# A change to a kernel

A Trainium2 kernel in Tile. Each change is traced through the code before it is run; then its result is given, and at the end why.

## The inputs

From the reference program:

~~~python
D_MODEL = 1024
BATCH = 1
SEQ = 512
DEPTH = 2
PLE_DIM = 256
N_MIXERS = 2
N_FOX_LAYERS = (DEPTH + 1) // 2
N_DIL_LAYERS = DEPTH // 2
FOX_HEADS = 16
FOX_HEAD_DIM = D_MODEL // FOX_HEADS
FOX_WIDTH = FOX_HEADS * FOX_HEAD_DIM
FOX_IN = 4 * FOX_WIDTH + FOX_HEADS
QUERY_BLOCK = 128
FORGET_BIAS_CENTER = 2.0
DIL_PATTERN = ((128, 1), (512, 4), (2048, 16))
DIL_GROUPS = len(DIL_PATTERN)
DIL_HEADS_PER_GROUP = 8
DIL_HEAD_DIM = D_MODEL // DIL_HEADS_PER_GROUP
DIL_HEADS = DIL_GROUPS * DIL_HEADS_PER_GROUP
DIL_QKV = DIL_HEADS * DIL_HEAD_DIM
DIL_WIDTH = DIL_HEADS_PER_GROUP * DIL_HEAD_DIM
DIL_IN = 3 * DIL_QKV + DIL_WIDTH
ALIBI_MAX_EXP = 8.0
RMS_EPS = 1e-6
kernel_name = "fox_dilated_hybrid_trunk"
_drawn_inputs = setup_inputs
def setup_inputs(seed: int = 0) -> dict:
    key = jax.random.key(seed)
    ks = jax.random.split(key, 14)
    f32 = jnp.float32
    nrm = lambda k, shape, fan_in: jax.random.normal(k, shape, f32) * fan_in ** -0.5
    return {
        "x": jax.random.normal(ks[0], (BATCH, SEQ, D_MODEL), f32),
        "p": jax.random.normal(ks[1], (DEPTH, BATCH, SEQ, PLE_DIM), f32),
        "fox_norm": 1.0 + 0.02 * jax.random.normal(ks[2], (N_FOX_LAYERS, D_MODEL), f32),
        "fox_w_in": nrm(ks[3], (N_FOX_LAYERS, D_MODEL, FOX_IN), D_MODEL),
        "fox_b_f": FORGET_BIAS_CENTER + 0.5 * jax.random.normal(ks[4], (N_FOX_LAYERS, FOX_HEADS), f32),
        "fox_w_out": nrm(ks[5], (N_FOX_LAYERS, FOX_WIDTH, D_MODEL), FOX_WIDTH),
        "dil_norm": 1.0 + 0.02 * jax.random.normal(ks[6], (N_DIL_LAYERS, D_MODEL), f32),
        "dil_w_in": nrm(ks[7], (N_DIL_LAYERS, D_MODEL, DIL_IN), D_MODEL),
        "dil_w_out": nrm(ks[8], (N_DIL_LAYERS, DIL_WIDTH, D_MODEL), DIL_WIDTH),
        "ple_w_up": nrm(ks[9], (DEPTH, PLE_DIM, D_MODEL), PLE_DIM),
        "ple_w_gate": nrm(ks[10], (DEPTH, D_MODEL, D_MODEL), D_MODEL),
        "final_norm": 1.0 + 0.02 * jax.random.normal(ks[11], (D_MODEL,), f32),
    }
def setup_inputs(seed=0):
    import zlib
    import numpy as np
    out = dict(_drawn_inputs(seed))
    spreads = {}
    factors = {'fox_norm': 7.237, 'dil_norm': 8.0, 'final_norm': 2.831}
    for name, (base, spread) in spreads.items():
        noise = np.random.default_rng([zlib.crc32(name.encode()), seed]).standard_normal(out[name].shape)
        drawn = base * np.exp(spread * noise) if base else spread * noise
        out[name] = __import__('jax').numpy.asarray(drawn.astype(out[name].dtype))
    for name, factor in factors.items():
        out[name] = (out[name] * factor).astype(out[name].dtype)
    return out
~~~

## The kernel

This version passes the check below. Parts that the changes do not touch are left out, as marked.

~~~python
from collections import deque
from contextlib import ExitStack
import concourse.bass as bass
import concourse.tile as tile
from concourse import mybir
from concourse._compat import with_exitstack
F32 = mybir.dt.float32
F32R = mybir.dt.float32r
I32 = mybir.dt.int32
AF = mybir.ActivationFunctionType
OP = mybir.AluOpType
PS = bass.MemoryType.PSUM
P, T, D, KT, NB = 128, 512, 1024, 8, 4
# ... lines 14 to 16 left out
def f32(ap):
    return ap.bitcast(F32)
@with_exitstack
def trunk_kernel(ctx, tc, x, p, fox_norm, fox_w_in, fox_b_f, fox_w_out, dil_norm, dil_w_in,
                 dil_w_out, ple_w_up, ple_w_gate, final_norm, out):
    nc = tc.nc
    PE, ACT, DVE, POOL, SP = nc.tensor, nc.scalar, nc.vector, nc.gpsimd, nc.sync
# ... lines 24 to 30 stand in the diff
        return f"{s}_{uid[0]}"
# ... lines 32 to 38 stand in the diff
        def add(self, w, k0, nk, c0, cw, pad=0):
            self.items.append((w, k0, nk, c0, cw, pad))
            return len(self.items) - 1
        def _load(self, i):
            w, k0, nk, c0, cw, pad = self.items[i]
            t = base.tile([P, nk, pad or cw], F32, tag="wraw", bufs=self.RAW, name=nm("wraw"))
            if pad:
                POOL.memset(t, 0.0)
            src = w[k0 * P:(k0 + nk) * P, c0:c0 + cw].rearrange("(k p) c -> p k c", p=P)
            SP.dma_start(t[:, :, :cw], src)
            self.raw[i] = t
        def _split(self, i):
            t = self.raw.pop(i)
            hi = base.tile(list(t.shape), F32R, tag="whi", bufs=self.SPLIT, name=nm("whi"))
            lo = base.tile(list(t.shape), F32R, tag="wlo", bufs=self.SPLIT, name=nm("wlo"))
            ACT.activation(hi, t, AF.Copy)
            DVE.tensor_tensor(lo, t, f32(hi), OP.subtract)
            self.parts[i] = (hi, lo)
        def prefetch(self, n):
            while self.nd < min(n, len(self.items)):
                self._load(self.nd)
                self.nd += 1
        def get(self, i):
            assert i == self.nu, (i, self.nu)
            self.nu += 1
            e = i + 1 + self.EARLY
            while self.ns < min(e, len(self.items)):
                self.prefetch(self.ns + 1)
                self._split(self.ns)
                self.ns += 1
            self.prefetch(i + 1 + self.AHEAD)
            return self.parts.pop(i)
    ws = Stream()
    fw, dw = fox_w_in[0], dil_w_in[0]
    def tok_granules(w, c0, nk=KT):
# ... lines 74 to 79 stand in the diff
    g_q, g_k, g_z = [], [], []
    for i in range(8):
        g_q.append(feat_granule(fw, i * P))
# ... lines 83 to 89 stand in the diff
    for hf in range(2):
        for g in range(3):
            g_dv[hf, g] = tok_granules(dw, 6144 + g * 1024 + hf * 512)
        for j in range(4 * hf, 4 * hf + 4):
            for g in range(3):
                g_dq[j, g] = feat_granule(dw, g * 1024 + j * P)
                g_dk[j, g] = feat_granule(dw, 3072 + g * 1024 + j * P)
            g_dz[j] = feat_granule(dw, 9216 + j * P)
    g_do = [tok_granules(dil_w_out[0], c * 512) for c in range(2)]
    g_g1 = [tok_granules(ple_w_gate[1], c * 512) for c in range(2)]
    class Side:
        def __init__(self):
            self.q, self.t, self.gens = deque(), 0, deque()
        def push(self, fn, lag=0):
            self.q.append((self.t + lag, fn))
        def tick(self, n=1.0):
            self.t += 1
            while self.q and self.q[0][0] <= self.t:
                self.q.popleft()[1]()
        def flush(self):
# ... lines 110 to 146 stand in the diff
        return a[:, k, :].rearrange("p (i r) -> p i r", r=4)[:, :, r]
    flip = [0]
    def feature_rows(act, granule, evac):
        wh, wl = ws.get(granule)
        t = bank(flip[0])
        flip[0] ^= 1
        for k in range(KT):
            xh, xl = act[0][:, k, :], act[1][:, k, :]
            PE.matmul(t, wh[:, k, :], xh, start=(k == 0), stop=False)
            PE.matmul(t, wh[:, k, :], xl, start=False, stop=False)
            PE.matmul(t, wl[:, k, :], xh, start=False, stop=(k == KT - 1))
            if k % 2 == 1:
                if k == KT - 1:
                    evac(t)
                yield
    def split_out(hi, lo, src):
# ... lines 163 to 170 stand in the diff
                           pattern=[[-1, P]], channel_multiplier=1)
    def act_pair(name):
        hi = base.tile([P, KT, T], F32R, tag="acthi", bufs=2, name=nm(name))
        lo = base.tile([P, KT, T], F32R, tag="actlo", bufs=2, name=nm(name))
        return hi, lo
    tb = [0]
    def transpose_to(act, k0, b, src):
        t = bank(4 + tb[0])
        tb[0] ^= 1
        for i in range(4):
            PE.transpose(t[:, i * P:(i + 1) * P], src[:, i * P:(i + 1) * P], ident)
        tv = t.rearrange("p (k n) -> p k n", k=4)
        split_out(act[0][:, k0:k0 + 4, b * P:(b + 1) * P],
                  act[1][:, k0:k0 + 4, b * P:(b + 1) * P], tv)
    def load_gain(g, pool, name):
        t = pool.tile([P, D], F32, tag="gain", bufs=1, name=nm(name))
        ACT.dma_start(t, bass.AP(tensor=g.tensor, offset=g.offset, ap=[[0, P], [1, D]]))
        return t
    def rstd_of(pool, ss):
# ... lines 190 to 195 stand in the diff
        for _ in range(3):
            DVE.scalar_tensor_tensor(t, y, xh, y, OP.mult, OP.mult)
            DVE.scalar_tensor_tensor(y, t, 1.5, y, OP.add, OP.mult)
# ... lines 199 to 218 stand in the diff
            for c in range(2):
                square_sum(sp, xs[b][:, c * 512:(c + 1) * 512], ss[:, c:c + 1])
            rstd = rstd_of(sp, ss)
# ... lines 222 to 242 stand in the diff
    POOL.affine_select(out=wide[:, 384:512], in_=wide[:, 384:512], compare_op=OP.is_ge, fill=BIG,
                       base=0, pattern=[[-1, P]], channel_multiplier=1)
    q1, q2, k1, k2 = ([fp.tile([P, T], F32R, name=f"{n}{s}") for s in "ab"]
                      for n in ("q1", "q2", "k1", "k2"))
    for s in range(2):
        o = 64 * (1 - s)
        DVE.memset(f32(q2[s])[o:o + 64], 0.0)
# ... lines 250 to 260 stand in the diff
    def f_evac(t):
        with tc.tile_pool(name="gate", bufs=1) as gp:
            u, e, w, l = (gp.tile([16, T], F32, name=nm("f")) for _ in range(4))
            ACT.activation(u, t[:16], AF.Identity, bias=bf)
            DVE.scalar_tensor_tensor(e, u, -1.0, u, OP.mult, OP.max)
            ACT.activation(e, e, AF.Exp, scale=-1.0)
            DVE.tensor_scalar(w, e, 1.0, None, OP.add)
            ACT.activation(l, w, AF.Ln)
            DVE.scalar_tensor_tensor(e, w, 1.0, e, OP.subtract, OP.subtract)
            ACT.activation(w, l, AF.Exp, scale=-1.0)
            DVE.tensor_tensor(e, e, w, OP.mult)
            DVE.tensor_tensor(l, l, e, OP.subtract)
            DVE.scalar_tensor_tensor(l, u, 0.0, l, OP.min, OP.subtract)
            DVE.tensor_tensor_scan(u, l, l, 0.0, OP.add, OP.bypass)
            ACT.activation(cc[:16], u, AF.Copy)
            DVE.tensor_tensor(cc[64:80], u, f32(cc[:16]), OP.subtract)
            ACT.preload_act_table_set("exp_and_others")
    drive(feature_rows(xnT, g_f, f_evac))
    drive(token_rows(xnT, range(4), g_v[1], blk, v_evac(1)))
    def q_evac(t):
        for s in range(2):
            a, o = 64 * s, 64 * (1 - s)
# ... lines 283 to 308 stand in the diff
            st["p"].append(pt)
            off = 0
            for b in range(NB):
                n = (b + 1) * P
                t = bank(2 + b % 2)
                nn = max(n, 256)
                PE.matmul(t[:, :nn], q1[s][:, b * P:(b + 1) * P], k1[s][:, :nn], start=True, stop=False)
                PE.matmul(t[:, :nn], q2[s][:, b * P:(b + 1) * P], k2[s][:, :nn], start=False, stop=True)
                DVE.tensor_tensor_reduce(out=pt[:, off:off + n], in0=t[:, :n], in1=wide[:, 512 - n:],
                                         scale=1.0, scalar=3e38, op0=OP.add, op1=OP.min,
# ... lines 319 to 333 stand in the diff
        for s in range(2):
            pt = st["p"][s]
            for grp in ((0,), (1,), (2, 3)):
                t = bank(4 + tb[0])
                tb[0] ^= 1
                n = 0
                for kb in grp:
                    for qb in range(kb, NB):
                        o = qb * (qb + 1) // 2 * P + kb * P
# ... lines 343 to 353 stand in the diff
                q0 = min(kb, 2) * P
# ... lines 355 to 470 stand in the diff
    POOL.affine_select(out=m0, in_=m0, compare_op=OP.is_ge, fill=BIG, base=P, pattern=[[-1, 256]],
                       channel_multiplier=1)
    POOL.affine_select(out=m0, in_=m0, compare_op=OP.is_ge, fill=BIG, base=0, pattern=[[1, 256]],
                       channel_multiplier=-1)
    POOL.iota(d1, pattern=[[-4, P]], base=0, channel_multiplier=4, allow_small_or_imprecise_dtypes=True)
    POOL.memset(m1, 0.0)
    POOL.affine_select(out=m1, in_=m1, compare_op=OP.is_ge, fill=BIG, base=0, pattern=[[-1, P]],
                       channel_multiplier=1)
    POOL.memset(m2, BIG)
    for n in range(32):
        POOL.affine_select(out=m2, in_=m2, compare_op=OP.not_equal, fill=0.0, base=-4 * n,
                           pattern=[[-1, P]], channel_multiplier=1)
    slope = lambda g, j: 2.0 ** (-8.0 * (g * 8 + j + 1) / 24)
    scale = 128 ** -0.5
    ozT2 = act_pair("ozT2")
    st_dram = {}
    def dil_scores(j, st):
        bias0 = dp.tile([P, 256], F32, tag="bias0", bufs=1, name=nm("bias0"))
        bias1 = dp.tile([P, 256], F32, tag="bias1", bufs=1, name=nm("bias1"))
        DVE.scalar_tensor_tensor(bias0, d0, slope(0, j), m0, OP.mult, OP.add)
        DVE.scalar_tensor_tensor(bias1[:, :P], d1, slope(1, j), m1, OP.mult, OP.add)
# ... lines 492 to 499 stand in the diff
            t = bank(2 + h)
            for b in (2 * h, 2 * h + 1):
                c0 = P if b == 0 else 0
                o = (b % 2) * 256
                PE.matmul(t[:, o + c0:o + 256], q[0][:, b * P:(b + 1) * P],
                          k[0][:, max(b - 1, 0) * P:(b + 1) * P], start=True, stop=True)
            for b in (2 * h, 2 * h + 1):
                c0 = P if b == 0 else 0
# ... lines 508 to 516 stand in the diff
            for r in (2 * h, 2 * h + 1):
                for g in (1, 2):
                    o = (r % 2) * 256 + (g - 1) * P
                    PE.matmul(t[:, o:o + P], q[g][:, r, :], k[g][:, r, :], start=True, stop=True)
            for r in (2 * h, 2 * h + 1):
# ... lines 522 to 551 stand in the diff
        for b in range(NB):
            c0 = P if b == 0 else 0
            DVE.tensor_scalar(p0[:, b, c0:], p0[:, b, c0:], w[:, 0, b:b + 1], None, OP.mult)
        for r in range(NB):
            DVE.tensor_scalar(p1[:, r, :], p1[:, r, :], w[:, 0, 4 + r:5 + r], None, OP.mult)
        yield
        yield
        pt0 = dp.tile([P, 8, P], F32, tag="pt0", bufs=1, name=nm("pt0"))
        pt1 = dp.tile([P, 8, P], F32, tag="pt1", bufs=1, name=nm("pt1"))
        for pp, pt, lo in ((p0, pt0, 1), (p1, pt1, 0)):
            for h in range(2):
                t = bank(4 + tb[0])
                tb[0] ^= 1
                first = lo if h == 0 else 0
                for n in range(first, 4):
                    m = 4 * h + n
                    PE.transpose(t[:, n * P:(n + 1) * P], pp[:, m // 2, (m % 2) * P:(m % 2 + 1) * P], ident)
                src = t[:, first * P:].rearrange("p (n q) -> p n q", q=P)
# ... lines 570 to 573 left out
                yield
        o0, o1 = bank(6), bank(7)
        for b in range(NB):
            cs = slice(b * P, (b + 1) * P)
            if b > 0:
                PE.matmul(o0[:, cs], v[0][:, b - 1, jc:jc + P], pt0[:, 2 * b, :], start=True, stop=False)
            PE.matmul(o0[:, cs], v[0][:, b, jc:jc + P], pt0[:, 2 * b + 1, :], start=(b == 0), stop=True)
        yield
        for r in range(NB):
            cs = slice(r * P, (r + 1) * P)
            for g in (1, 2):
                PE.matmul(o1[:, cs], v[g][:, r, jc:jc + P], pt1[:, 2 * r + g - 1, :],
                          start=(g == 1), stop=(g == 2))
        u = dp.tile([P, T], F32, tag="u", bufs=2, name=nm("u"))
        ACT.activation(u.rearrange("p (i r) -> p r i", r=4), o1.rearrange("p (r i) -> p r i", r=4), AF.Copy)
        DVE.tensor_tensor(u, o0, u, OP.add)
# ... lines 590 to 597 stand in the diff
        for g in range(3):
            def dv_evac(b, t, g=g, v=v):
                if b % 2:
# ... lines 601 to 610 stand in the diff
                for nme, gr, sc in (("q", g_dq, -scale), ("k", g_dk, 1.0)):
                    shape = [P, T] if g == 0 else [P, 4, P]
                    d = dp.tile(shape, F32, tag=f"{nme}{g}", bufs=1, name=nm(nme))
                    st[nme].append(d)
# ... lines 615 to 638 stand in the diff
def kernel(**inputs):
    import numpy as _np
    import concourse.bacc as _bacc
    import concourse.tile as _tile
    from concourse import mybir as _mybir
    from concourse.bass_utils import run_bass_kernel_spmd as _run
    nc = _bacc.Bacc("TRN2", target_bir_lowering=False, num_devices=1)
    arrays, args = {}, []
    for name in _INS:
        a = _np.ascontiguousarray(inputs[name])
        arrays[f"in_{name}_dram"] = a
        args.append(nc.dram_tensor(f"in_{name}_dram", a.shape, _mybir.dt.from_np(a.dtype), kind="ExternalInput").ap())
    for i, (shape, dtype) in enumerate(_OUTS):
        dt = _mybir.dt.from_np(_np.dtype(dtype))
        args.append(nc.dram_tensor(f"out_{i}_dram", shape, dt, kind="ExternalOutput").ap())
# ... lines 654 to 658 left out
~~~

## The check

Each version is built for the chip and then run in the instruction-level simulator with its race detector on. The run must end, and the outputs must be finite and agree with the reference within bounds. A version can fail by a data race, a semaphore race, a deadlock, NaN or inf, wrong values, a read of memory that it has not written, or a refusal by the build. The simulator fills memory that was never written with NaN and refuses most reads of bytes that still belong to an earlier tile. Tile gives a tile its slot at its first write; tiles of one tag take their slots in the order in which the code first writes them, while other ready work may be reordered; a deadlock over slots is found when the kernel is built.

## Change 1, to the kernel above

~~~diff
--- before.py
+++ after.py
@@ -24,7 +24,6 @@
     base = ctx.enter_context(tc.tile_pool(name="base", bufs=1))
     ps = ctx.enter_context(tc.tile_pool(name="ps", bufs=1, space=PS))
     dram = ctx.enter_context(tc.tile_pool(name="dram", bufs=1, space=bass.MemoryType.DRAM))
-    ctx.enter_context(tc.manual_schedule())
     uid = [0]
     def nm(s):
         uid[0] += 1
@@ -32,7 +31,7 @@
     def bank(i):
         return ps.tile([P, 512], F32, tag=f"bank{i}", bufs=1, name=nm("ps"))
     class Stream:
-        RAW, SPLIT, AHEAD, EARLY = 3, 3, 3, 1
+        RAW, SPLIT, AHEAD, EARLY = 3, 5, 3, 1
         def __init__(self):
             self.items, self.raw, self.parts = [], {}, {}
             self.nd = self.ns = self.nu = 0
@@ -74,6 +73,7 @@
         return [ws.add(w, k, 2, c0, 512) for k in range(0, nk, 2)]
     def feat_granule(w, c0):
         return ws.add(w, 0, KT, c0, P)
+    g_up0 = [ws.add(ple_w_up[0], 0, 2, c * 512, 512) for c in range(2)]
     g_v = [tok_granules(fw, 2048)]
     g_f = ws.add(fw, 0, KT, 4096, 16, pad=P)
     g_v.append(tok_granules(fw, 2560))
@@ -83,7 +83,6 @@
         g_k.append(feat_granule(fw, 1024 + i * P))
         g_z.append(feat_granule(fw, 3072 + i * P))
     g_fo = [tok_granules(fox_w_out[0], c * 512) for c in range(2)]
-    g_up0 = [ws.add(ple_w_up[0], 0, 2, c * 512, 512) for c in range(2)]
     g_g0 = [tok_granules(ple_w_gate[0], c * 512) for c in range(2)]
     g_up1 = [ws.add(ple_w_up[1], 0, 2, c * 512, 512) for c in range(2)]
     g_dv, g_dq, g_dk, g_dz = {}, {}, {}, {}
@@ -110,37 +109,51 @@
             while self.q:
                 self.q.popleft()[1]()
     side = Side()
-    def drive(main, gen=None, rate=1.0):
-        acc = 0.0
-        for _ in main:
+    chain = deque()
+    def step(n=1):
+        for _ in range(n):
+            while chain:
+                try:
+                    next(chain[0])
+                    break
+                except StopIteration:
+                    chain.popleft()
+    def drive(main, steps=1):
+        for i, _ in enumerate(main):
             side.tick()
-            if gen is not None:
-                acc += rate
-                while acc >= 1.0:
-                    acc -= 1.0
-                    next(gen, None)
-    def finish(gen):
-        for _ in gen:
-            pass
-    def token_rows(act, banks, granules, lhs, evac, group=1, nk=KT):
+            step(steps if isinstance(steps, int) else steps[i])
+    def finish():
+        while chain:
+            step()
+    def token_rows(act, banks, granules, lhs, evac, group=1, nk=KT, halves=False):
         tiles = [None] * NB
         ng = len(granules)
         for g0 in range(0, ng, group):
-            parts = [(gi, *ws.get(granules[gi])) for gi in range(g0, g0 + group)]
+            parts = {}
             for b in range(NB):
                 if tiles[b] is None:
                     tiles[b] = bank(banks[b])
-                for gi, wh, wl in parts:
-                    for kk in range(2):
-                        k = 2 * gi + kk
-                        xh, xl = lhs(act[0], k, b), lhs(act[1], k, b)
-                        first, last = k == 0, k == nk - 1
-                        PE.matmul(tiles[b], xh, wh[:, kk, :], start=first, stop=False)
-                        PE.matmul(tiles[b], xh, wl[:, kk, :], start=False, stop=False)
-                        PE.matmul(tiles[b], xl, wh[:, kk, :], start=False, stop=last)
-                if g0 + group == ng:
-                    evac(b, tiles[b])
-                yield
+                end = g0 + group >= ng
+                cols = ((0, 256), (256, 512)) if halves and b == NB - 1 and end else ((0, 512),)
+                for c0, c1 in cols:
+                    for gi in range(g0, min(g0 + group, ng)):
+                        if gi not in parts:
+                            parts[gi] = ws.get(granules[gi])
+                        wh, wl = parts[gi]
+                        o = tiles[b][:, c0:c1]
+                        for kk in range(2):
+                            k = 2 * gi + kk
+                            xh, xl = lhs(act[0], k, b), lhs(act[1], k, b)
+                            first, last = k == 0, k == nk - 1
+                            PE.matmul(o, xh, wh[:, kk, c0:c1], start=first, stop=False)
+                            PE.matmul(o, xh, wl[:, kk, c0:c1], start=False, stop=False)
+                            PE.matmul(o, xl, wh[:, kk, c0:c1], start=False, stop=last)
+                        if gi == ng - 1:
+                            if len(cols) > 1:
+                                evac(b, o, c0, c1)
+                            else:
+                                evac(b, o)
+                        yield
     def blk(a, k, b):
         return a[:, k, b * P:(b + 1) * P]
     def residue(a, k, r):
@@ -163,8 +176,6 @@
         ACT.activation(hi, src, AF.Copy)
         DVE.tensor_tensor(lo, src, f32(hi), OP.subtract)
     ident = base.tile([P, P], F32, name="ident")
-    dist = base.tile([P, 256], F32, name="dist")
-    tmp0 = base.tile([P, 256], F32, name="tmp0")
     def consts():
         POOL.memset(ident, 0.0)
         POOL.affine_select(out=ident, in_=ident, compare_op=OP.not_equal, fill=1.0, base=0,
@@ -190,6 +201,8 @@
         w = pool.tile([P, 4], F32, tag="rstd", bufs=4, name=nm("rstd"))
         ms, xh, y, t = (w[:, i:i + 1] for i in range(4))
         DVE.tensor_tensor(ms, ss[:, 0:1], ss[:, 1:2], OP.add)
+        for i in range(2, ss.shape[1]):
+            DVE.tensor_tensor(ms, ms, ss[:, i:i + 1], OP.add)
         DVE.tensor_scalar(ms, ms, 1.0 / D, EPS, OP.mult, OP.add)
         DVE.tensor_scalar(xh, ms, -0.5, None, OP.mult)
         DVE.tensor_scalar(y.bitcast(I32), ms.bitcast(I32), -0.5, 1597463007.0, OP.mult, OP.add)
@@ -199,20 +212,44 @@
         return y
     def square_sum(pool, src, acc):
         j = pool.tile([P, 512], F32, tag="junk", bufs=1, name=nm("junk"))
-        ACT.activation(j, src, AF.Square, accum_out=acc)
+        ACT.activation(j[:, :src.shape[1]], src, AF.Square, accum_out=acc)
     fox = ExitStack()
     vp = fox.enter_context(tc.tile_pool(name="foxv", bufs=1))
     xnT = act_pair("xnT")
+    up_dram = [[dram.tile([P, D], F32, name=f"up{l}_dram{b}") for b in range(NB)] for l in range(2)]
+    h_dram = [dram.tile([P, D], F32, name=f"h_dram{b}") for b in range(NB)]
+    def load_p(L, pool):
+        pin = pool.tile([P, NB, 256], F32, tag="pin", bufs=1, name=nm("pin"))
+        for b in range(NB):
+            SP.dma_start(pin[:, b, :], p[L, 0, b * P:(b + 1) * P, :])
+        return pin
+    def up_rows(L, pool, pin, granules):
+        pT = [pool.tile([P, 2, T], F32R, tag=f"pT{i}", bufs=1, name=nm("pT")) for i in range(2)]
+        for k in range(2):
+            t = bank(4 + tb[0])
+            tb[0] ^= 1
+            for b in range(NB):
+                PE.transpose(t[:, b * P:(b + 1) * P], pin[:, b, k * P:(k + 1) * P], ident)
+            split_out(pT[0][:, k, :], pT[1][:, k, :], t)
+        for c in range(2):
+            def evac(b, t):
+                u = pool.tile([P, 512], F32, tag="upo", bufs=3, name=nm("upo"))
+                ACT.activation(u, t, AF.Copy, scale=0.5)
+                SP.dma_start(up_dram[L][b][:, c * 512:(c + 1) * 512], u)
+            yield from token_rows(pT, range(4), [granules[c]], blk, evac, nk=2)
     with tc.tile_pool(name="start", bufs=1) as sp:
-        xs = []
-        for b in range(NB):
-            t = sp.tile([P, D], F32, tag="x", bufs=4, name=nm("x"))
-            ACT.dma_start(t, x[0, b * P:(b + 1) * P, :])
-            xs.append(t)
-            if b == 0:
-                gain = load_gain(fox_norm, sp, "gain")
-                ws.prefetch(2)
         consts()
+        pin = load_p(0, sp)
+        ws.prefetch(1)
+        xs = [sp.tile([P, D], F32, tag="x", bufs=4, name=nm("x")) for _ in range(NB)]
+        def load_x(b):
+            SP.dma_start(xs[b], x[0, b * P:(b + 1) * P, :])
+        load_x(0)
+        ws.prefetch(2)
+        load_x(1)
+        gain = load_gain(fox_norm, sp, "gain")
+        load_x(2)
+        load_x(3)
         ACT.preload_act_table_set("natural_log_exp_and_others")
         def start_block(b):
             ss = sp.tile([P, 2], F32, tag="ss", bufs=2, name=nm("ss"))
@@ -222,21 +259,22 @@
             xn = sp.tile([P, D], F32, tag="xn", bufs=2, name=nm("xn"))
             DVE.scalar_tensor_tensor(xn, xs[b], rstd, gain, OP.mult, OP.mult)
             for c in range(2):
-                transpose_to(xnT, 4 * c, b, xn[:, c * 512:(c + 1) * 512])
-        start_block(0)
+                side.push(lambda c=c: transpose_to(xnT, 4 * c, b, xn[:, c * 512:(c + 1) * 512]), 1)
         v_hi = vp.tile([P, NB, D], F32R, name="v_hi")
         v_lo = vp.tile([P, NB, D], F32R, name="v_lo")
         def v_evac(c):
             def f(b, t):
                 split_out(v_hi[:, b, c * 512:(c + 1) * 512], v_lo[:, b, c * 512:(c + 1) * 512], t)
             return f
-        n = 0
-        for _ in token_rows(xnT, range(4), g_v[0], blk, v_evac(0), group=2):
-            n += 1
-            if n < NB:
-                start_block(n)
-            else:
-                side.tick()
+        for n, _ in enumerate(up_rows(0, sp, pin, g_up0)):
+            side.tick()
+            if n in (4, 7):
+                start_block((n - 4) // 3)
+        side.flush()
+        for n, _ in enumerate(token_rows(xnT, range(4), g_v[0], blk, v_evac(0), group=4)):
+            side.tick()
+            if n in (1, 4):
+                start_block(2 + (n - 1) // 3)
     fp = fox.enter_context(tc.tile_pool(name="fox", bufs=1))
     wide = fp.tile([P, 512], F32, name="wide")
     DVE.memset(wide, 0.0)
@@ -250,11 +288,9 @@
         DVE.memset(f32(q2[s])[o:o + 2], 1.0)
         DVE.memset(f32(k2[s])[o:o + 64], 0.0)
     PTN = 1408
-    pth = [fp.tile([P, PTN], F32R, name=f"pth{s}") for s in range(2)]
-    ptl = [fp.tile([P, PTN], F32R, name=f"ptl{s}") for s in range(2)]
-    for s in range(2):
-        DVE.memset(f32(pth[s])[:, 1152:1280], 0.0)
-        DVE.memset(f32(ptl[s])[:, 1152:1280], 0.0)
+    pth, ptl = (fp.tile([P, PTN], F32R, name=n) for n in ("pth", "ptl"))
+    DVE.memset(f32(pth)[:, 1152:1280], 0.0)
+    DVE.memset(f32(ptl)[:, 1152:1280], 0.0)
     bf = fp.tile([16, 1], F32, name="bf")
     ACT.dma_start(bf, fox_b_f.rearrange("o h -> h o"))
     cc = fp.tile([P, T], F32R, name="cc")
@@ -283,26 +319,29 @@
             ACT.activation(q1[s][a:a + 64], t[a:a + 64], AF.Copy, scale=-0.125)
             DVE.scalar_tensor_tensor(q1[s][o:o + 64], t[a:a + 64], -0.125, f32(q1[s])[a:a + 64],
                                      OP.mult, OP.subtract)
-            DVE.tensor_copy(q2[s][a:a + 64], f32(q1[s])[a:a + 64])
-    def k_evac(i):
+            ACT.activation(q2[s][a:a + 64], t[a:a + 64], AF.Copy, scale=-0.125)
+    def c_rows(i):
+        for s in range(2):
+            o = 64 * (1 - s)
+            POOL.dma_start(k2[s][o:o + 2], cc.rearrange("(s p) n -> s p n", s=2)[:, 2 * i + s, :])
+    def k_evac(t):
+        for s in range(2):
+            a, o = 64 * s, 64 * (1 - s)
+            ACT.activation(k1[s][a:a + 64], t[a:a + 64], AF.Copy)
+            DVE.tensor_tensor(k2[s][a:a + 64], t[a:a + 64], f32(k1[s])[a:a + 64], OP.subtract)
+            ACT.activation(k1[s][o:o + 64], t[a:a + 64], AF.Copy)
+    def silu2_evac(dst):
         def f(t):
-            for s in range(2):
-                a, o = 64 * s, 64 * (1 - s)
-                POOL.dma_start(k2[s][o:o + 2],
-                               cc.rearrange("(s p) n -> s p n", s=2)[:, 2 * i + s, :])
-                ACT.activation(k1[s][a:a + 64], t[a:a + 64], AF.Copy)
-                DVE.tensor_tensor(k2[s][a:a + 64], t[a:a + 64], f32(k1[s])[a:a + 64], OP.subtract)
-                DVE.tensor_copy(k1[s][o:o + 64], f32(k1[s])[a:a + 64])
-        return f
-    def silu2_evac(pool, dst):
-        def f(t):
-            th = pool.tile([P, T], F32, tag="th", bufs=1, name=nm("th"))
-            ACT.activation(th, t, AF.Tanh, scale=0.5)
-            DVE.scalar_tensor_tensor(dst, th, 1.0, t, OP.add, OP.mult)
+            ACT.activation(dst, t, AF.Tanh, scale=0.5)
+            DVE.scalar_tensor_tensor(dst, dst, 1.0, t, OP.add, OP.mult)
         return f
     ozT = act_pair("ozT")
     def fox_scores(st):
-        st["p"], st["l"] = [], []
+        st["p"] = []
+        late = deque()
+        def normalize(w, b, pr):
+            DVE.reciprocal(w[:, 8 + b:9 + b], w[:, 4 + b:5 + b])
+            DVE.tensor_scalar(pr, pr, w[:, 8 + b:9 + b], None, OP.mult)
         for s in range(2):
             pt = fp.tile([P, 1280], F32, tag="prob", bufs=2, name=nm("prob"))
             w = fp.tile([P, 12], F32, tag="fstat", bufs=4, name=nm("fstat"))
@@ -319,15 +358,14 @@
                                          accum_out=w[:, b:b + 1])
                 ACT.activation(pt[:, off:off + n], pt[:, off:off + n], AF.Exp, scale=-1.0,
                                bias=w[:, b:b + 1], accum_out=w[:, 4 + b:5 + b])
+                while len(late) > 1:
+                    late.popleft()()
+                late.append(lambda w=w, b=b, pr=pt[:, off:off + n]: normalize(w, b, pr))
                 off += n
                 if b > 0:
                     yield
-            DVE.reciprocal(w[:, 8:12], w[:, 4:8])
-            off = 0
-            for b in range(NB):
-                n = (b + 1) * P
-                DVE.tensor_scalar(pt[:, off:off + n], pt[:, off:off + n], w[:, 8 + b:9 + b], None, OP.mult)
-                off += n
+        while late:
+            late.popleft()()
     PTO = (0, 512, 896, 1152)
     def fox_values(i, st, sz):
         oz = fp.tile([P, T], F32, tag="oz", bufs=1, name=nm("oz"))
@@ -343,11 +381,11 @@
                         PE.transpose(t[:, n:n + P], pt[:, o:o + P], ident)
                         n += P
                 if grp == (2, 3):
-                    split_out(pth[s][:, 896:1152], ptl[s][:, 896:1152], t[:, :256])
-                    split_out(pth[s][:, 1280:1408], ptl[s][:, 1280:1408], t[:, 256:384])
+                    split_out(pth[:, 896:1152], ptl[:, 896:1152], t[:, :256])
+                    split_out(pth[:, 1280:1408], ptl[:, 1280:1408], t[:, 256:384])
                 else:
                     o = PTO[grp[0]]
-                    split_out(pth[s][:, o:o + n], ptl[s][:, o:o + n], t[:, :n])
+                    split_out(pth[:, o:o + n], ptl[:, o:o + n], t[:, :n])
                 yield
             ot = bank(6 + s)
             for kb in range(NB):
@@ -355,116 +393,85 @@
                 n = T - q0
                 o = PTO[kb]
                 vh, vl = (v[:, kb, i * P:(i + 1) * P] for v in (v_hi, v_lo))
-                PE.matmul(ot[:, q0:], vh, pth[s][:, o:o + n], start=(kb == 0), stop=False)
-                PE.matmul(ot[:, q0:], vh, ptl[s][:, o:o + n], start=False, stop=False)
-                PE.matmul(ot[:, q0:], vl, pth[s][:, o:o + n], start=False, stop=(kb == NB - 1))
+                PE.matmul(ot[:, q0:], vh, pth[:, o:o + n], start=(kb == 0), stop=False)
+                PE.matmul(ot[:, q0:], vh, ptl[:, o:o + n], start=False, stop=False)
+                PE.matmul(ot[:, q0:], vl, pth[:, o:o + n], start=False, stop=(kb == NB - 1))
             a = 64 * s
             DVE.scalar_tensor_tensor(oz[a:a + 64], ot[a:a + 64], 0.5, sz[a:a + 64], OP.mult, OP.mult)
+            if s == 1:
+                split_out(ozT[0][:, i, :], ozT[1][:, i, :], oz)
             yield
-        split_out(ozT[0][:, i, :], ozT[1][:, i, :], oz)
-        yield
-    tail = None
+    c_rows(0)
     for i in range(8):
-        drive(feature_rows(xnT, g_q[i], q_evac), tail)
-        drive(feature_rows(xnT, g_k[i], k_evac(i)), tail, 1.25)
-        if tail is not None:
-            finish(tail)
+        drive(feature_rows(xnT, g_q[i], q_evac), (2, 1, 1, 1))
+        if i > 0:
+            c_rows(i)
+        drive(feature_rows(xnT, g_k[i], k_evac), 1)
         st = {}
-        sc = fox_scores(st)
         sz = fp.tile([P, T], F32, tag="sz", bufs=2, name=nm("sz"))
-        drive(feature_rows(xnT, g_z[i], silu2_evac(fp, sz)), sc, 1.5)
-        finish(sc)
-        tail = fox_values(i, st, sz)
-    def mid_layer(L, act, g_out, g_up, g_gate, resid, prev_tail, prev_stack, nxt, g_next=None,
-                  up_from=None):
-        st = {"open": True}
+        chain.extend((fox_scores(st), fox_values(i, st, sz)))
+        drive(feature_rows(xnT, g_z[i], silu2_evac(sz)), (1 if i else 0, 1, 2, 1))
+    def mid_layer(L, act, g_out, g_gate, resid, prev, g_next, done, halves=False):
         env = {}
         def open_mid():
-            prev_stack.close()
-            mp = env["pool"] = ctx_mid.enter_context(tc.tile_pool(name=f"mid{L}", bufs=1))
+            finish()
+            prev.close()
+            mp = env["pool"] = mid.enter_context(tc.tile_pool(name=f"mid{L}", bufs=1))
             env["h"] = mp.tile([P, NB, D], F32, name=nm("h"))
             env["up"] = mp.tile([P, NB, D], F32, name=nm("up"))
-            env["xr"] = []
             for b in range(NB):
-                t = mp.tile([P, D], F32, tag="xr", bufs=4, name=nm("xr"))
-                SP.dma_start(t, resid(b))
-                env["xr"].append(t)
+                SP.dma_start(env["h"][:, b, :], resid(b))
+            for b in range(NB):
+                SP.dma_start(env["up"][:, b, :], up_dram[L][b])
             env["hT"] = act_pair("hT")
-            if up_from is not None:
-                for b in range(NB):
-                    SP.dma_start(env["up"][:, b, :], up_from[b])
+            env["gain"] = load_gain(g_next, mp, "gain")
+            env["ss"] = mp.tile([P, NB, 3], F32, name=nm("ss"))
         def out_evac(c):
             def f(b, t):
-                if "pool" not in env:
-                    finish(prev_tail)
+                if not env:
                     open_mid()
-                s = slice(c * 512, (c + 1) * 512)
-                DVE.tensor_tensor(env["h"][:, b, s], t, env["xr"][b][:, s], OP.add)
-                side.push(lambda: transpose_to(env["hT"], 4 * c, b, env["h"][:, b, s]), 2)
+                h = env["h"][:, b, c * 512:(c + 1) * 512]
+                DVE.tensor_tensor(h, t, h, OP.add)
+                side.push(lambda: transpose_to(env["hT"], 4 * c, b, h), 2)
             return f
-        drive(token_rows(act, range(4), g_out[0], blk, out_evac(0)), prev_tail, 1.25)
+        drive(token_rows(act, range(4), g_out[0], blk, out_evac(0)))
         drive(token_rows(act, range(4), g_out[1], blk, out_evac(1)))
-        mp, h, up, hT = env["pool"], env["h"], env["up"], env["hT"]
-        if g_up is not None:
-            drive(up_rows(L, mp, g_up, up, None))
-        gain = load_gain(g_next, mp, "gain")
-        ss = mp.tile([P, NB, 2], F32, name=nm("ss"))
+        mp, h, up, hT, ss = (env[n] for n in ("pool", "h", "up", "hT", "ss"))
         def gate_evac(c):
-            def f(b, t):
-                s = slice(c * 512, (c + 1) * 512)
-                th = mp.tile([P, 512], F32, tag="th", bufs=2, name=nm("th"))
+            def f(b, t, c0=0, c1=512):
+                s = slice(c * 512 + c0, c * 512 + c1)
+                th = mp.tile([P, 512], F32, tag="th", bufs=3, name=nm("th"))[:, :c1 - c0]
                 ACT.activation(th, t, AF.Tanh, scale=0.5)
                 DVE.scalar_tensor_tensor(th, th, 1.0, up[:, b, s], OP.add, OP.mult)
                 DVE.tensor_tensor(h[:, b, s], h[:, b, s], th, OP.add)
-                square_sum(mp, h[:, b, s], ss[:, b, c:c + 1])
-                if c == 1:
-                    nxt(b, mp, h, ss[:, b, :], gain)
+                n = c + (c0 > 0)
+                square_sum(mp, h[:, b, s], ss[:, b, n:n + 1])
+                if halves and b == NB - 1:
+                    DVE.tensor_tensor(h[:, b, s], h[:, b, s], env["gain"][:, s], OP.mult)
+                if s.stop == D:
+                    done(b, mp, h, ss[:, b, :n + 1], env["gain"])
             return f
         drive(token_rows(hT, range(4), g_gate[0], blk, gate_evac(0)))
-        drive(token_rows(hT, range(4), g_gate[1], blk, gate_evac(1)))
-    def up_rows(L, pool, granules, dst, spill):
-        pT = [pool.tile([P, 2, T], F32R, tag=f"pT{i}", bufs=1, name=nm("pT")) for i in range(2)]
-        pin = pool.tile([P, NB, 256], F32, tag="pin", bufs=1, name=nm("pin"))
-        SP.dma_start(pin, p[L, 0].rearrange("(b p) c -> p b c", p=P))
-        for k in range(2):
-            t = bank(4 + tb[0])
-            tb[0] ^= 1
-            for b in range(NB):
-                PE.transpose(t[:, b * P:(b + 1) * P], pin[:, b, k * P:(k + 1) * P], ident)
-            split_out(pT[0][:, k, :], pT[1][:, k, :], t)
+        drive(token_rows(hT, range(4), g_gate[1], blk, gate_evac(1), group=4, halves=halves))
+        return mp
+    xn2T = []
+    def to_dil(b, mp, h, ss, gain):
+        if b == 0:
+            xn2T.append(act_pair("xn2T"))
+        SP.dma_start(h_dram[b], h[:, b, :])
+        rstd = rstd_of(mp, ss)
+        xn = mp.tile([P, D], F32, tag="xn", bufs=2, name=nm("xn"))
+        DVE.scalar_tensor_tensor(xn, h[:, b, :], rstd, gain, OP.mult, OP.mult)
         for c in range(2):
-            def evac(b, t):
-                s = slice(c * 512, (c + 1) * 512)
-                ACT.activation(dst[:, b, s], t, AF.Copy, scale=0.5)
-                if spill is not None and c == 1:
-                    SP.dma_start(spill[b], dst[:, b, :])
-            yield from token_rows(pT, (0, 1, 2, 3), [granules[c]], blk, evac, nk=2)
-    h_dram = [dram.tile([P, D], F32, name=f"h_dram{b}") for b in range(NB)]
-    up_dram = [dram.tile([P, D], F32, name=f"up_dram{b}") for b in range(NB)]
-    ctx_mid = ExitStack()
-    xn2 = {}
-    def to_dil(b, mp, h, ss, gain):
-        def f():
-            if b == 0:
-                xn2["T"] = act_pair("xn2T")
-            rstd = rstd_of(mp, ss)
-            xn = mp.tile([P, D], F32, tag="xn", bufs=2, name=nm("xn"))
-            DVE.scalar_tensor_tensor(xn, h[:, b, :], rstd, gain, OP.mult, OP.mult)
-            SP.dma_start(h_dram[b], h[:, b, :])
-            xn2[b] = xn
-            for c in range(2):
-                side.push(lambda c=c: transpose_to(xn2["T"], 4 * c, b, xn[:, c * 512:(c + 1) * 512]), 2)
-        side.push(f, 1)
-        xn2["pool"], xn2["h"] = mp, h
-    mid_layer(0, ozT, g_fo, g_up0, g_g0, lambda b: x[0, b * P:(b + 1) * P, :], tail, fox,
-              to_dil, g_next=dil_norm)
-    up1 = xn2["pool"].tile([P, NB, D], F32, tag="up1", bufs=1, name="up1")
-    drive(up_rows(1, xn2["pool"], g_up1, up1, up_dram))
+            side.push(lambda c=c: transpose_to(xn2T[0], 4 * c, b, xn[:, c * 512:(c + 1) * 512]), 3)
+    mid = ExitStack()
+    mp = mid_layer(0, ozT, g_fo, g_g0, lambda b: x[0, b * P:(b + 1) * P, :], fox, dil_norm, to_dil)
+    drive(up_rows(1, mp, load_p(1, mp), g_up1))
     side.flush()
-    ctx_mid.close()
+    mid.close()
     dil = ExitStack()
     dp = dil.enter_context(tc.tile_pool(name="dil", bufs=1))
-    xT = xn2["T"]
+    xT = xn2T[0]
     d0, m0, d1, m1, m2 = (dp.tile([P, n], F32, name=f"dm{i}") for i, n in enumerate((256, 256, P, P, P)))
     POOL.iota(d0, pattern=[[-1, 256]], base=P, channel_multiplier=1, allow_small_or_imprecise_dtypes=True)
     POOL.memset(m0, 0.0)
@@ -492,8 +499,8 @@
         DVE.scalar_tensor_tensor(bias1[:, P:], d1, slope(2, j), m2, OP.mult, OP.add)
         p0 = dp.tile([P, NB, 256], F32, tag="p0", bufs=2, name=nm("p0"))
         p1 = dp.tile([P, NB, 256], F32, tag="p1", bufs=2, name=nm("p1"))
-        own = dp.tile([P, 2, 8], F32, tag="own", bufs=2, name=nm("own"))
-        oth = dp.tile([P, 2, 8], F32, tag="oth", bufs=2, name=nm("oth"))
+        own = dp.tile([P, 8, 2], F32, tag="own", bufs=2, name=nm("own"))
+        oth = dp.tile([P, 8, 2], F32, tag="oth", bufs=2, name=nm("oth"))
         st.update(p0=p0, p1=p1, own=own, oth=oth)
         q, k = st["q"], st["k"]
         for h in range(2):
@@ -508,9 +515,9 @@
                 o = (b % 2) * 256
                 DVE.tensor_tensor_reduce(out=p0[:, b, c0:], in0=t[:, o + c0:o + 256], in1=bias0[:, c0:],
                                          scale=1.0, scalar=3e38, op0=OP.add, op1=OP.min,
-                                         accum_out=own[:, 0, b:b + 1])
+                                         accum_out=own[:, b, 0:1])
                 ACT.activation(p0[:, b, c0:], p0[:, b, c0:], AF.Exp, scale=-1.0,
-                               bias=own[:, 0, b:b + 1], accum_out=own[:, 1, b:b + 1])
+                               bias=own[:, b, 0:1], accum_out=own[:, b, 1:2])
             yield
         for h in range(2):
             t = bank(2 + h)
@@ -522,30 +529,28 @@
                 o = (r % 2) * 256
                 DVE.tensor_tensor_reduce(out=p1[:, r, :], in0=t[:, o:o + 256], in1=bias1,
                                          scale=1.0, scalar=3e38, op0=OP.add, op1=OP.min,
-                                         accum_out=own[:, 0, 4 + r:5 + r])
+                                         accum_out=own[:, 4 + r, 0:1])
                 ACT.activation(p1[:, r, :], p1[:, r, :], AF.Exp, scale=-1.0,
-                               bias=own[:, 0, 4 + r:5 + r], accum_out=own[:, 1, 4 + r:5 + r])
+                               bias=own[:, 4 + r, 0:1], accum_out=own[:, 4 + r, 1:2])
             yield
-        da = dram.tile([2, T], F32, tag="sta", bufs=2, name=nm("sta"))
-        db = dram.tile([2, T], F32, tag="stb", bufs=2, name=nm("stb"))
-        for s in range(2):
-            POOL.dma_start(da[s].rearrange("(b p) -> p b", p=P), own[:, s, 0:4])
-            POOL.dma_start(db[s].rearrange("(i r) -> i r", r=4), own[:, s, 4:8])
-        for s in range(2):
-            POOL.dma_start(oth[:, s, 0:4], db[s].rearrange("(b p) -> p b", p=P))
-            POOL.dma_start(oth[:, s, 4:8], da[s].rearrange("(i r) -> i r", r=4))
+        da = dram.tile([T, 2], F32, tag="sta", bufs=2, name=nm("sta"))
+        db = dram.tile([T, 2], F32, tag="stb", bufs=2, name=nm("stb"))
+        SP.dma_start(da.rearrange("(b p) s -> p b s", p=P), own[:, 0:4, :])
+        SP.dma_start(db.rearrange("(i r) s -> i r s", r=4), own[:, 4:8, :])
+        POOL.dma_start(oth[:, 4:8, :], da.rearrange("(i r) s -> i r s", r=4))
+        POOL.dma_start(oth[:, 0:4, :], db.rearrange("(b p) s -> p b s", p=P))
     def dil_values(j, st, sz):
-        for _ in range(6):
+        for _ in range(4):
             yield
         own, oth, p0, p1, v = st["own"], st["oth"], st["p0"], st["p1"], st["v"]
         jc = (j % 4) * P
         w = dp.tile([P, 4, 8], F32, tag="alpha", bufs=2, name=nm("alpha"))
-        DVE.tensor_tensor(w[:, 2, :], own[:, 0, :], oth[:, 0, :], OP.min)
-        DVE.tensor_tensor(w[:, 0, :], w[:, 2, :], own[:, 0, :], OP.subtract)
-        DVE.tensor_tensor(w[:, 1, :], w[:, 2, :], oth[:, 0, :], OP.subtract)
+        DVE.tensor_tensor(w[:, 2, :], own[:, :, 0], oth[:, :, 0], OP.min)
+        DVE.tensor_tensor(w[:, 0, :], w[:, 2, :], own[:, :, 0], OP.subtract)
+        DVE.tensor_tensor(w[:, 1, :], w[:, 2, :], oth[:, :, 0], OP.subtract)
         ACT.activation(w[:, 0:2, :], w[:, 0:2, :], AF.Exp)
-        DVE.tensor_tensor(w[:, 2, :], w[:, 0, :], own[:, 1, :], OP.mult)
-        DVE.tensor_tensor(w[:, 3, :], w[:, 1, :], oth[:, 1, :], OP.mult)
+        DVE.tensor_tensor(w[:, 2, :], w[:, 0, :], own[:, :, 1], OP.mult)
+        DVE.tensor_tensor(w[:, 3, :], w[:, 1, :], oth[:, :, 1], OP.mult)
         DVE.tensor_tensor(w[:, 2, :], w[:, 2, :], w[:, 3, :], OP.add)
         DVE.reciprocal(w[:, 3, :], w[:, 2, :])
         DVE.tensor_tensor(w[:, 0, :], w[:, 0, :], w[:, 3, :], OP.mult)
@@ -590,8 +595,6 @@
         DVE.scalar_tensor_tensor(u, u, 0.5, sz, OP.mult, OP.mult)
         split_out(ozT2[0][:, j, :], ozT2[1][:, j, :], u)
         yield
-    tail = None
-    v = None
     for hf in range(2):
         v = [dp.tile([P, NB, 512], F32, tag=f"v{g}", bufs=(2 if g == 0 else 1), name=nm("v"))
              for g in range(3)]
@@ -601,10 +604,7 @@
                     ACT.activation(v[g][:, b, :], t, AF.Copy)
                 else:
                     DVE.tensor_copy(v[g][:, b, :], t)
-            drive(token_rows(xT, range(4), g_dv[hf, g], blk if g == 0 else residue, dv_evac), tail)
-            if tail is not None and g == 0:
-                finish(tail)
-                tail = None
+            drive(token_rows(xT, range(4), g_dv[hf, g], blk if g == 0 else residue, dv_evac))
         for j in range(4 * hf, 4 * hf + 4):
             st = {"q": [], "k": [], "v": v}
             for g in range(3):
@@ -615,24 +615,27 @@
                     def qk_evac(t, d=d, g=g, sc=sc):
                         src = t if g == 0 else t.rearrange("p (i r) -> p r i", r=4)
                         ACT.activation(d, src, AF.Copy, scale=sc)
-                    drive(feature_rows(xT, gr[j, g], qk_evac), tail)
-            if tail is not None:
-                finish(tail)
+                    drive(feature_rows(xT, gr[j, g], qk_evac))
+            finish()
             sz = dp.tile([P, T], F32, tag="sz", bufs=2, name=nm("sz"))
-            sc_gen = dil_scores(j, st)
-            drive(feature_rows(xT, g_dz[j], silu2_evac(dp, sz)), sc_gen)
-            finish(sc_gen)
-            tail = dil_values(j, st, sz)
+            chain.extend((dil_scores(j, st), dil_values(j, st, sz)))
+            drive(feature_rows(xT, g_dz[j], silu2_evac(sz)), (0, 1, 1, 1))
     def to_out(b, mp, h, ss, gain):
         rstd = rstd_of(mp, ss)
         o = mp.tile([P, D], F32, tag="o", bufs=2, name=nm("o"))
-        DVE.scalar_tensor_tensor(o, h[:, b, :], rstd, gain, OP.mult, OP.mult)
-        SP.dma_start(out[0, b * P:(b + 1) * P, :], o)
-    ctx_mid = ExitStack()
-    mid_layer(1, ozT2, g_do, None, g_g1, lambda b: h_dram[b], tail, dil, to_out,
-              g_next=final_norm, up_from=up_dram)
+        dst = out[0, b * P:(b + 1) * P, :]
+        if b == NB - 1:
+            DVE.tensor_scalar(o[:, :512], h[:, b, :512], rstd, None, OP.mult)
+            ACT.activation(o[:, 512:], h[:, b, 512:], AF.Copy, scale=rstd)
+            SP.dma_start(dst[:, :512], o[:, :512])
+            ACT.dma_start(dst[:, 512:], o[:, 512:])
+        else:
+            DVE.scalar_tensor_tensor(o, h[:, b, :], rstd, gain, OP.mult, OP.mult)
+            SP.dma_start(dst, o)
+    mid = ExitStack()
+    mid_layer(1, ozT2, g_do, g_g1, lambda b: h_dram[b], dil, final_norm, to_out, halves=True)
     side.flush()
-    ctx_mid.close()
+    mid.close()
 _INS = ['x', 'p', 'fox_norm', 'fox_w_in', 'fox_b_f', 'fox_w_out', 'dil_norm', 'dil_w_in', 'dil_w_out',
         'ple_w_up', 'ple_w_gate', 'final_norm']
 _OUTS = [((1, 512, 1024), 'float32')]
~~~

### Trace

1. Hunks, in order.
- `tc.manual_schedule()` goes. `SPLIT` becomes 5 (tags whi/wlo). `g_up0` moves to the front of the stream.
- `drive` now steps one shared deque `chain`; `token_rows` fetches granules lazily, yields per granule and block, and gains `halves`.
- `dist`/`tmp0` go; `rstd_of` sums any number of columns; `square_sum` takes narrower sources.
- New `load_p`/`up_rows` spill to DRAM tiles `up_dram[L][b]`; the start is reordered, tags pin, pT0/1, upo, x, xn, banks 0-5.
- One `pth`/`ptl` pair instead of two. `c_rows`, `k_evac`, `silu2_evac` are rewritten; normalization is deferred through `late`.
- `mid_layer` loads the residual into `h`; `ss` is `[P, NB, 3]`; `to_dil` is rewritten.
- `own`/`oth` become `[P, 8, 2]`, exchanged through `[T, 2]` DRAM tiles; lag 6 becomes 4.
- `to_out` splits the last block; the gain is folded into `h` there.

2. Does the stream order still match `assert i == self.nu`? Items: up0 (2), v[0] (4), f, v[1] (4), q/k/z for eight i, fo, g0, up1, the dilated items, do, g1. Calls: `up_rows(0)`, v[0], f, v[1], q,k,z, then g_fo, g_g0, `up_rows(1)`. Within a dilated j the calls are q,k for each g, then z, as added. They match.

3. Can whi/wlo starve with `group=4`? Granules m..m+3 are held over all four blocks, and `get(m+3)` also splits m+4 because EARLY is 1. That makes five live, SPLIT is 5. The next split, m+5, comes at `get(m+4)`, after every matmul on m. For raw, after `get(i)` splits reach i+1 and loads i+3: two waiting in three slots. During a `get` at most three are alive. No cycle.

4. Start phase. `up_rows(0)` yields 8 times; blocks 0 and 1 start at n=4 and n=7, then `side.flush()` emits the transposes. In the v[0] loop there are 16 yields: `start_block(2)` at n=1 pushes with lag 1, emitted at n=2; block 3 starts at n=4, emitted at n=5. Block 2 matmuls begin after n=7, block 3 after n=11. xn has two slots: block 2's write follows block 0's transposes, and block 3's (n=4) follows block 1's. The lambda reads `b` and `xn` of its own call. No read precedes its write, and sp closes with nothing pending.

5. Fox chain, counted. `fox_scores` yields 6 times (b=1,2,3 for two s), `fox_values` 8. Steps: z0 (0,1,2,1) = 4, so scores(0) is at 4. q1 (2,1,1,1): scores 5 and 6 at the first yield, then values 1,2,3. k1: values 4-7. z1 first step: value 8; the next pops values and starts scores(1), reaching 4 at the end of z1. The pattern repeats for every i.
- Could `q_evac(i)` or `c_rows(i)` be emitted before scores(i-1) read q1/k2? Score matmuls end at step 6, the first yield of q(i); `q_evac` comes before the fourth. Closed.
- Do scores(i) start before `k_evac(i)`? They start at the second z step. No.
- prob has 2 slots; values(i-1) have finished before scores(i) begin.

6. Handover to `mid_layer(0)` is the tightest place. Scores(7) has steps 5 and 6 left, in bank(2) and bank(3), while `token_rows` holds banks 0-3 over four granules. After b=0 step 5 takes bank 2; after b=1 step 6 takes bank 3; then b=2 first writes bank 2 and b=3 bank 3. Each score tile's last reader precedes in the code. One step later would have been a slot cycle; the count misses it. ozT column 7 is written by step 14, which is yield 10; k=6,7 are read from yield 12 on. `open_mid` calls `finish()` before closing fox.

7. Single `pth`: s=1's split_out overwrites after s=0's matmuls in code, a WAR that Tile orders. The zero stripe 1152:1280 is never overwritten: writes are 0:512, 512:896, 896:1152, 1280:1408. kb=3 reads 1152:1408. Good.

8. Values of q/k: `q2[a]` now comes by ACT from the same PSUM with the same scale and dtype as `q1[a]`, so it equals the high part; `k1[o]` likewise. The ones and the c rows in q2/k2 remain. `late` binds w, b, pr as defaults; the leftovers drain before the generator ends, so transposes see normalized rows. In-place `dst` in silu2 is RAW, which Tile orders.

9. `mid_layer`. hT transposes of the last out block land after the first gate yield, while c=1 columns are first read at gi=2. acthi order: xnT, ozT, hT, xn2T, ozT2, hT; with two slots each reuse follows the last read of the tile two back. In `to_dil` lag 3 with four yields per block emits block b's transposes before block b+1's xn. `up_rows(1)` writes `up_dram[1]` before layer 1 reads it; the remaining side work is flushed before `mid.close()`.

10. Halves. For b=3 the columns are 0:256 then 256:512, n = 1 then 2, and `done` fires only at `s.stop == D`, with ss columns 0..2 all written. The second half's start=True clears the bits of the whole bank; the Trainium skill states that only bits clear, not data, and the first half's accumulation is complete. ACT reads the first half before, in code, and Tile serializes same-bank pairs of two engines within a tile. Gain reaches 0:512 in `gate_evac(0)` and both halves in `gate_evac(1)`, each after its square sum; `to_out` then omits it. Correct.

11. `ACT.activation(..., AF.Copy, scale=rstd)`: a `[P,1]` scale operand. The Trainium skill says scale may be a per-partition pointer; Copy has its own operand handling, so a small doubt stays.

12. Dilated chain. Scores yield 4, values 12 (4+2+4+1+1); z gives 3. The fourth score (bank 3) follows the first yield of the next drive: in dv and in g_do that is before b=3 takes bank 3. At j=3 the 13 steps left fit within dv g=0's 16, so v1/v2 (one slot) are free before g=1's evac. At j=7 ozT2 column 7 is written by the last values step, yield 13. But gi=3 reads k=7 from b=0 after yield 12.

13. Exact check of that: before gi=3 b=0, 12 yields give 12 steps: score 4, then values 1-11. Values yield 11 stands after the o0 matmuls; the o1 matmuls and `split_out(ozT2[0][:, j, :], ...)` come in values step 12, which is chain step 13, run after the yield of gi=3, b=0. Recount of values yields: pad 4, two after the scaling (6), two h for each of two pairs (10), one after o0 (11), one final (12). Score 4 uses step 1, so values 11 is step 12. Thus gi=3, b=0 emits its k=7 matmuls, reading `ozT2[...][:, 7, 0:128]`, before the code that writes it. Is there an earlier `finish()`? The one in `open_mid` runs in `out_evac(0)`, after those matmuls. The z tuple (0,1,1,1) gives exactly 3, and `finish()` precedes the extension, so no extra step exists.

14. Consequence: block 0's k=7 columns of ozT2 were never written for that tile. Its slot earlier held hT(0), so the read meets unwritten or stale bytes. Tile's order follows the code, so the read comes before the write on every schedule. ozT at layer 0 has four spare steps by step 6, so only this place fails.

15. Space at fox plus gate, in bytes: base 119296, vp 32768, fp about 48416, gate 8192: 208672 against about 212,800. It fits.

16. Ranking: the early read of `ozT2[:, 7, 0:128]` at the layer-1 output projection is certain on every schedule. It would show as a read of memory not written for that tile or still holding hT; wrong values or NaN are the next ways it could appear. Nothing earlier in the walk fails.

Verdict before the run: it reads memory that it has not written, or goes out of bounds (chance of passing: 12 in 100).

### Result

The version read memory that it had not written, or went out of bounds.

~~~text
RuntimeError: Attempt to read data for sbuf tensor ozT2_521_3556 (id: 326) accessed memory that's potentially conflicting with
  - hT_400_2767 (line 184, id: 238)
~~~

## Trying a fix

Step 13 found it: the message's `ozT2` is the tile whose column 7 is read unwritten, and `hT` is layer 0's earlier tile in that slot. The repair must supply one chain step before the output projection; `drive` of `g_dz[j]` can give it, keeping the shortened exchange lag.

~~~diff
--- before.py
+++ after.py
@@ -620,5 +620,5 @@
             sz = dp.tile([P, T], F32, tag="sz", bufs=2, name=nm("sz"))
             chain.extend((dil_scores(j, st), dil_values(j, st, sz)))
-            drive(feature_rows(xT, g_dz[j], silu2_evac(sz)), (0, 1, 1, 1))
+            drive(feature_rows(xT, g_dz[j], silu2_evac(sz)), (0, 1, 1, 2))
     def to_out(b, mp, h, ss, gain):
         rstd = rstd_of(mp, ss)
~~~

All four score yields now fall inside the z drive, so values yield n follows projection yield n. The write of column 7 comes at yield 12, just before gi=3, b=0 reads it. The added step uses bank 3, which is free there, and values still end before v1 and v2 are rewritten. Slot order hardly changes. The main risk is a fault in the layer-1 tail, such as the halves or the split output, that the stopped run had not reached. Chance of passing: 88 in 100.

The patched version passed the check.

The run confirms that the added step puts the write of column 7 before its read and that the layer 1 tail holds in the simulator; the patched version was not run on a chip. The patch cures the fault. It gives up some spacing: for every head, the last two score steps run together after the last z yield. The try's words that the step must come "before the output projection" are too strict: it need only come before the code of gi=3, b=0. An extra step in the `g_out[0]` drive before gi=3 would have confined the change to the handovers, since both layers share that drive.

## Why change 1 failed

The rule comes from the code: `ozT2` column block 7 must be written before the output projection reads it. Tile orders the two by the order in which the code emits them, so a later `finish()` in `open_mid` cannot supply the write.

The old kernel passed the tail at rate 1.25. Its 14 yields, with `dil_scores` already finished, were complete by yield 12.

A chip would likely be harmed too (not run): the code places the read before the write, so stale data would be multiplied.

The trace in hindsight. Step 13 decided it, and its recount of 4 and 12 yields holds. Its words "run after the yield of gi=3, b=0" are false, as is "yield 13" for this write in step 12: the `finish()` in `open_mid` runs chain step 13, after those matmuls but before that yield. The message settles which outcome of step 16's list appears, and confirms the slot of the first `hT` in step 14.

Step 6 is false in "One step later would have been a slot cycle": bank 2 is taken by b=2 and bank 3 by b=3, so steps 5 and 6 moved one yield later still precede both.

Step 14 is false in "four spare steps": the layer 0 write comes with yield 10 and the read follows yield 12, so two are spare.

Step 4 is false for block 0 in "then `side.flush()` emits the transposes": pushed at n=4 with lag 1, they are emitted at the tick of n=5, and only block 1's are left to the flush.

The doubt in step 11 about a pointer scale on Copy is likely settled by the patched version passing.

To carry over. When work is moved into a shared generator queue stepped by the main loop, count the steps left at each handover and check that the step which writes an output runs before the first yield interval that reads it, not merely before a later `finish()`.
